# A change to a kernel

A Trainium2 kernel in raw Bass. Each change is traced through the code before it is run; then its result is given, and at the end why.

## The inputs

From the reference program:

~~~python
D_MODEL = 1024
BATCH = 1
SEQ = 256
DEPTH = 2
N_META = 16
BLOCK = 128
SSD_HEADS = 8
SSD_HEAD_DIM = 64
SSD_D = SSD_HEADS * SSD_HEAD_DIM
SSD_GROUPS = 2
SSD_STATE = 64
SSD_CONV = 4
SSD_CONV_DIM = SSD_D + 2 * SSD_GROUPS * SSD_STATE
FOX_HEADS = 4
FOX_HEAD_DIM = 64
FOX_D = FOX_HEADS * FOX_HEAD_DIM
MLA_HEADS = 4
MLA_Q_LORA = 256
MLA_KV_LORA = 128
MLA_NOPE = 64
MLA_ROPE = 32
MLA_V = 64
MLA_D = MLA_HEADS * MLA_V
ROPE_THETA = 10000.0
D_MIX = SSD_D + FOX_D + MLA_D
IN_SIZES = [SSD_D, SSD_CONV_DIM, SSD_HEADS,
            FOX_D, FOX_D, FOX_D, FOX_HEADS,
            MLA_Q_LORA, MLA_KV_LORA, MLA_ROPE]
N_IN = sum(IN_SIZES)
IN_SPLITS = [int(s) for s in np.cumsum(IN_SIZES)[:-1]]
D_FF = 2816
ALPHA = (2 * DEPTH) ** 0.25
BETA = (8 * DEPTH) ** -0.25
EPS = 1e-5
POOL_WIDTH = D_MODEL // 4
FOURIER_WIDTH = D_MODEL // 4
ATTN_WIDTH = D_MODEL // 2
POOL_WINDOWS = (2, 4, 8, 16)
N_POOL_GROUPS = len(POOL_WINDOWS)
POOL_GROUP_DIM = POOL_WIDTH // N_POOL_GROUPS
def setup_inputs(seed=0):
    out = dict(first_inputs(seed))
    for name, value in second_inputs(seed + 1).items():
        if name != "x":
            out[name + "_2"] = value
    return out
def setup_inputs(seed=0):
    import zlib
    import numpy as np
    out = dict(_drawn_inputs(seed))
    spreads = {}
    factors = {'conv_b': 3.887,
     'd_skip': 8.0,
     'ssd_norm_g': 5.646,
     'mla_q_norm_g': 8.0,
     'mla_kv_norm_g': 8.0,
     'lam_k1_2': 5.152,
     'lam_k2_2': 8.0}
    for name, (base, spread) in spreads.items():
        noise = np.random.default_rng([zlib.crc32(name.encode()), seed]).standard_normal(out[name].shape)
        drawn = base * np.exp(spread * noise) if base else spread * noise
        out[name] = __import__('jax').numpy.asarray(drawn.astype(out[name].dtype))
    for name, factor in factors.items():
        out[name] = (out[name] * factor).astype(out[name].dtype)
    return out
~~~

## The kernel

This version passes the check below. Parts that the changes do not touch are left out, as marked.

~~~python
from contextlib import ExitStack
import numpy as np
import concourse.bass as bass
from concourse import mybir
F32 = mybir.dt.float32
F32R = mybir.dt.float32r
ALU = mybir.AluOpType
ACT = mybir.ActivationFunctionType
AX_X = mybir.AxisListType.X
P = 128
D = 1024
KD = D // P
DEPTH = 2
SEQ = 256
N_META = 16
T1 = SEQ + N_META
T2 = SEQ
N1 = T1 + 2
X_PITCH = 288
# ... lines 20 to 35 left out
MISC, CKV, CQ0, XBC0, Z0 = 0, 1, 2, 4, 15
FQ, FK, FV = (10, 13), (11, 14), (12, 19)
# ... lines 38 to 47 left out
TRI = [0, 272, 416]
TRI_W = [T1 - t for t, _ in TILES]
QTILES = [(0, N_META), (N_META, P), (N_META + P, P)]
# ... lines 51 to 56 stand in the diff
PT_K1, PT_META, PT_END1, PT_END2, PT_W = 2 * P, 3 * P, 3 * P + N_META, 3 * P + N_META + 48, 4 * P
P1 = {}
_n = 0
# ... lines 60 to 72 left out
PRM_W = max(P1_W, P2_W)
# ... lines 74 to 79 left out
for _name, _w in (("ident", 128), ("onesD", 128), ("ones256", 128), ("ones128", 128), ("eps1", 1), ("eps2", 1), ("one", 1),
                  ("after", 432), ("tri", 432), ("rot", 128), ("rep", 128), ("reprot", 128), ("cos", T1), ("sin", T1),
# ... lines 82 to 89 left out
def shape_constants():
# ... lines 91 to 96 left out
    put("ones256", np.full((P, P), 1.0 / 256))
    put("ones128", np.full((P, P), 1.0 / 128))
# ... lines 99 to 149 left out
        self.sem, self.per_layer, self.start = sem, per_layer, start
    def at(self, layer, n):
        return layer * self.per_layer + (n + self.start)
def build(nc, hidden0, w_up, w_down, w_in1, w_out1, w_in2, w_out2, prm1, prm2, consts, out):
    with ExitStack() as ctx:
# ... lines 155 to 158 left out
        def signal(name, per_layer, start=0):
            return Signal(sem(name), per_layer, start)
# ... lines 161 to 164 left out
        x_hi_all = sb("x_hi", [P, KD * X_PITCH], F32R)
        sb("gap1", [P, 96])
        x_lo_all = sb("x_lo", [P, KD * X_PITCH], F32R)
        sb("gap2", [P, 16])
        rstd = sb("rstd", [P, T1])
        h = sb("h", [P, KD, T1])
        pj = sb("pj", [P, IN1, T1])
        PLAIN_HALF = KD * X_PITCH + 96
        PLAIN_AT, PLAIN_W = 640, PLAIN_HALF + KD * X_PITCH
        assert 2 * T1 <= PLAIN_AT and PLAIN_AT + PLAIN_W <= IN1 * T1
        plain = nc.alloc_sbuf_tensor_at("plain", [P, PLAIN_W], F32R, offset=nc.sbuf_base - (IN1 * T1 - PLAIN_AT) * 4)
        silu = sb("silu", [P, 2, T1])
        prod = sb("prod", [P, 2, T1])
        prm = sb("prm", [P, PRM_W])
# ... lines 179 to 182 left out
        neg_mean = sb("neg_mean", [P, T1])
# ... lines 184 to 191 left out
        ps = ctx.enter_context(nc.psum_tensor("ps", [P, 8, 512], F32))
# ... lines 193 to 203 left out
        def con(name, w=128, rows=slice(0, P)):
            return cst[rows, CC[name]:CC[name] + w]
# ... lines 206 to 209 left out
        x_hi, x_lo = chunks(x_hi_all, KD, X_PITCH), chunks(x_lo_all, KD, X_PITCH)
# ... lines 211 to 286 left out
        proj_scaled = signal("proj_scaled", IN1)
        proj_ready = signal("proj_ready", IN1)
        rows_u = signal("rows_u", 1)
# ... lines 290 to 295 stand in the diff
        kr_raw = signal("kr_raw", 1)
        kr_ready = signal("kr_ready", 1)
        uq_done = signal("uq_done", 1)
        ukv_done = signal("ukv_done", 1)
        qn_ready = signal("qn_ready", 1)
        kv_ready = signal("kv_ready", 1)
        qrot_done = signal("qrot_done", 1)
        qr_ready = signal("qr_ready", 1)
# ... lines 304 to 316 left out
        yz_ready = signal("yz_ready", 4)
# ... lines 318 to 358 left out
        xc = take(6, T1)
# ... lines 360 to 364 left out
        cqn = take(3, T1)
        qn = take(2, T1)
        qr = take(T1)
        kn = take(2, T1)
        kr = take(T1)
        qraw = take(T1)
# ... lines 371 to 376 left out
        rot_t = prob.rearrange("p a w -> p (a w)")[:, 3 * T1:5 * T1].rearrange("p (a t) -> p a t", a=2)
        lat_sq = prob.rearrange("p a w -> p (a w)")[:, 0:3 * T1].rearrange("p (a t) -> p a t", a=3)
# ... lines 379 to 414 left out
        wcol, wblk = small[:, 64:68], small[:, 68:68 + IN1]
# ... lines 416 to 424 left out
        IN_BANKS, PAIR_BANK, T_BANK = 3, 3, 5
# ... lines 426 to 431 left out
        block = ctx.enter_context(nc.Block())
        @block.sync
        def _(sp):
# ... lines 435 to 459 left out
            def load_part(k0, k1, landed):
                dst = raw[:, 0, 0:2 * W_NARROW].rearrange("p (u w) -> p u w", u=2)[:, :, k0 * P:k1 * P]
                src = w_up[0].rearrange("p (u w) -> p u w", u=2)[:, :, k0 * P:k1 * P]
                sp.dma_start(dst, src).then_inc(landed, 16)
# ... lines 464 to 476 left out
            for c, (k0, k1) in enumerate(OUT_PARTS):
                sp.wait_ge(out_ready, c + 1)
                sp.dma_start(out[:, k0:k1, :], pj[:, k0:k1, 0:T2]).then_inc(stored, 16)
            sp.wait_ge(stored, 16 * len(OUT_PARTS))
        @block.tensor
        def _(pe):
# ... lines 483 to 488 left out
            def narrow_unit(turn, j, u, dst, T, xs=None):
                xa, xb = xs or x_of(T)
                pe.wait_ge(lo_done, turn * 4 + (2 * j + u + 1))
                for k in range(KD):
                    c = u * W_NARROW + k * P
                    last = three(dst, j, slice(c, c + P), xa[:, k, 0:T], xb[:, k, 0:T], k == 0, k == KD - 1)
                last.then_inc(unit_used, 1)
            def first_pair(turn, event, bank, T, xs=None, before={}, order=range(KD), ready=x_ready):
                xa, xb = xs or x_of(T)
                pe.wait_ge(lo_done, turn * 4 + 2)
                for n, k in enumerate(order):
                    if n in before:
                        before[n]()
                    pe.wait_ge(ready, event * KD + (n + 1))
# ... lines 503 to 582 left out
            def level_variance(norm, T):
# ... lines 584 to 586 left out
                mm(ps[:, 7, 0:T], con("onesD"), squares[KD - 1][:, 0:T], start=False, stop=True).then_inc(square_mean, 1)
            def mean(norm, T):
                pe.wait_ge(h_summed, norm + 1)
                mm(ps[:, 6, 0:T], con("onesD"), h_sum[:, 0:T], start=True, stop=False)
                pe.wait_ge(resid_ready, norm * KD + (KD + CREDIT))
                mm(ps[:, 6, 0:T], con("onesD"), h[:, KD - 1, T1 - T:T1], start=False, stop=True).then_inc(mean_ready, 1)
            def mean_square(sums, last_square, n_squares, T):
                pe.wait_ge(sq_summed, sums)
                mm(ps[:, 7, 0:T], con("onesD"), sq_sum[:, 0:T], start=True, stop=False)
                pe.wait_ge(last_square, n_squares)
                mm(ps[:, 7, 0:T], con("onesD"), pj[:, 2 * KD - 1, 0:T], start=False, stop=True).then_inc(var_ready, 1)
            def rms_mean_square(norm):
                mean_square(norm + 3 * DEPTH, rms_sq, norm * KD + KD, T2)
            def first_square(k):
                pe.wait_ge(rms_sq, k + 1)
                last = mm(ps[:, 7, 0:T2], con("onesD"), y_squares[:, k, :], start=k == 0, stop=k == KD - 1)
# ... lines 603 to 625 left out
            def out_proj(turn0, event, resid, T, xs, bank, before={}, order=range(KD)):
                pe.wait_ge(resid_ready, resid * KD + CREDIT)
                first_pair(turn0, event, bank, T, xs, before, order)
                for m in range(2, KD):
# ... lines 630 to 647 stand in the diff
                    mm(ps[:, 3, 0:T1], con("rep", rows=slice(0, ROPE)), krope, start=True, stop=True)
                    mm(ps[:, 4, 0:T1], con("reprot", rows=slice(0, ROPE)), krope, start=True, stop=True)\
                        .then_inc(kr_raw.sem, 1)
# ... lines 651 to 657 left out
                def up_queries():
                    pe.wait_ge(cqn_ready.sem, cqn_ready.at(l, 1))
                    pe.wait_ge(tokrow_ready.sem, tokrow_ready.at(l, 1))
# ... lines 661 to 667 stand in the diff
                    for b in range(2):
                        c = P1["ukv"] + P * b
                        mm(ps[:, 5 + b, 0:T1], prm[:, c:c + P], cqn[:, 2, :], start=True, stop=True)
                    c = P1["ukv"] + 2 * P
                    for i, (t, n) in enumerate(TILES[0:2]):
                        mm(ps[0:n, 7, 256 * i:256 * i + 256], cqn[:, 2, t:t + n], prm[:, c:c + 256], start=True, stop=True)
                    t, n = TILES[2]
                    for b in range(2):
                        last = mm(ps[0:n, 5 + b, T1:T1 + P], cqn[:, 2, t:t + n], prm[:, c + P * b:c + P * b + P],
                                  start=True, stop=True)
# ... lines 678 to 684 stand in the diff
                    for i, (t, n) in enumerate(TILES):
                        for c in range(4):
                            last = tr(ps[0:n, X_BANK[i], P * c:P * c + P], xc[:, c, t:t + n], ident)
                        last.then_inc(xs_t.sem, 1)
                def ssd_g():
                    pe.wait_ge(tok_ready.sem, tok_ready.at(l, 2))
                    for i, (t, n) in enumerate(TILES):
                        for g in range(2):
                            rows = slice(64 * g, 64 * g + 64)
                            last = mm(ps[0:n, T_BANK + g, TRI[i]:TRI[i] + TRI_W[i]], xc[rows, 4, t:t + n], xc[rows, 5, t:T1],
                                      start=True, stop=True)
                    last.then_inc(g_ready.sem, 1)
                def ssd_y(c):
# ... lines 698 to 701 left out
                    if c == 2:
                        pe.wait_ge(proj_scaled.sem, proj_scaled.at(l, 18))
# ... lines 704 to 714 left out
                def ssd_sums():
                    pe.wait_ge(proj_scaled.sem, proj_scaled.at(l, 19))
                    pe.wait_ge(y_taken.sem, y_taken.at(l, 4))
                    for g in range(2):
                        pe.wait_ge(sqy_ready.sem, sqy_ready.at(l, g + 1))
                        for c in range(2):
                            last = mm(ps[:, YSS_BANK[g], 0:T1], con("ones256"), ssd_sq[g][:, c, :], start=c == 0, stop=c == 1)
                    last.then_inc(yss_ready.sem, 1)
                def fox_values(c):
                    pe.wait_ge(proj_ready.sem, proj_ready.at(l, FV[c] + 1))
# ... lines 725 to 731 left out
                def att_s(pair):
                    if pair == 0:
                        pe.wait_ge(kr_ready.sem, kr_ready.at(l, 1))
                        pe.wait_ge(qr_ready.sem, qr_ready.at(l, 1))
# ... lines 736 to 738 left out
                    if fox:
                        pe.wait_ge(proj_ready.sem, proj_ready.at(l, FK[half] + 1))
                    heads = (2 * pair, 2 * pair + 1)
                    order = (2, 1, 0)[:3 - Q_FIRST[l]]
                    def dst(i, e):
# ... lines 744 to 765 left out
                def att_t(pair):
# ... lines 767 to 773 left out
                    for e in range(2):
                        bank, p = T_BANK + e, prob[:, (2 * pair + e) % 4, :]
# ... lines 776 to 778 left out
                    for e in range(2):
                        bank, p = T_BANK + e, prob[:, (2 * pair + e) % 4, :]
# ... lines 781 to 854 left out
            def mixer2(l, turn0, event, norm):
                def block(i):
                    if i >= IN_BANKS:
                        pe.wait_ge(proj2_ready.sem, proj2_ready.at(l, i - IN_BANKS + 1))
                    narrow_unit(turn0 + i // 4, (i // 2) % 2, i % 2, ps[:, i % IN_BANKS, 0:T2], T2)
                def feature_sums():
# ... lines 861 to 865 left out
                    mm(ps[:, 6, 510:512], con("ccos"), pj[:, F0:F0 + 2, 0], start=True, stop=True).then_inc(pq_done.sem, 1)
# ... lines 867 to 934 left out
                def att_o(hh):
# ... lines 936 to 943 left out
                    dst = ps[:, O2_BANK[hh], 256 * (hh % 2):256 * (hh % 2) + T2]
# ... lines 945 to 1028 left out
        def _(act):
            fn = nc.scalar.activation
            def hi_unit(j, u, width):
                c = slice(u * width, (u + 1) * width)
                fn(w_hi[:, j, c], raw[:, j, c], ACT.Copy).then_inc(hi_done, 1)
# ... lines 1034 to 1053 left out
            def first_cast(it, j, T):
# ... lines 1055 to 1057 left out
                fn(hid_of(T)[0][:, f, 0:T], src, ACT.Copy).then_inc(first_casts, 1)
            def up(q, turn0, T, crossing=False):
                def turn(it, next_width):
# ... lines 1061 to 1064 left out
                    for j in range(2):
# ... lines 1066 to 1068 left out
                        fn(silu[:, j, 0:T], silu[:, j, 0:T], ACT.Silu).then_inc(silu_done, 1)
# ... lines 1070 to 1080 left out
            def high(table, gain, k, T, N):
                fn(x_of(N)[0][:, k, 0:T], h[:, k, T1 - T:T1], ACT.Identity, scale=par(table, gain, k)).then_inc(xh_ready, 1)
            def square(norm, resid, m, T):
                act.wait_ge(resid_ready, resid * KD + (m + 1 + CREDIT))
                if isinstance(m, int):
                    dst, src = pj[:, KD + m, 0:T], h[:, m, T1 - T:T1]
                else:
                    dst, src = pj[:, bass.ds(m + KD, 1), 0:T], h[:, bass.ds(m, 1), T1 - T:T1]
                fn(dst, src, ACT.Square).then_inc(rms_sq, 1)
            def closing_gain(k):
                fn(pj[:, k, 0:T2], h[:, k, T1 - T2:T1], ACT.Identity, scale=par(P2, "nextg", k)).then_inc(gained, 1)
# ... lines 1092 to 1139 left out
            def root(number, T, eps):
# ... lines 1141 to 1143 left out
                fn(rstd[:, 0:T], std[:, 0, 0:T], ACT.Exp, scale=-0.5).then_inc(std_ready, 1)
# ... lines 1145 to 1147 left out
            def plain_high(gain, k, T):
                fn(plain_hi[:, k, 0:T], h[:, k, T1 - T:T1], ACT.Identity, scale=plain_par(gain, k)).then_inc(plain_high_done, 1)
# ... lines 1150 to 1185 left out
            def level_norm(norm, next_turn, T):
# ... lines 1187 to 1193 left out
                fn(rstd[:, 0:T], std[:, 0, 0:T], ACT.Exp, scale=-0.5).then_inc(std_ready, 1)
            def level_up(q, turn0, level, T):
# ... lines 1196 to 1199 left out
                def pair(it, j, width):
# ... lines 1201 to 1205 left out
                    fn(silu[:, j, 0:T], silu[:, j, 0:T], ACT.Silu, bias=wcol[:, 2 * j:2 * j + 1]).then_inc(silu_done, 1)
# ... lines 1207 to 1211 left out
                    fn(hid_of(T)[0][:, f, 0:T], prod[:, j:j + 1, 0:T], ACT.Copy).then_inc(cast_done, 1)
# ... lines 1213 to 1222 left out
            def before_mixer_down(turn0, norm, T):
                for m in range(KD):
                    last = m == KD - 1
                    split_next(turn0 + m // 2, m % 2, W_NARROW if last else W_WIDE)
                    if last:
                        for n, name in enumerate(("ln1b", "ln1g")):
                            fn(x_hi[:, :, T + n:T + n + 1], par(P1, name, 0, KD).rearrange("p (k a) -> p k a", a=1), ACT.Copy)
# ... lines 1230 to 1236 left out
            def crossing_norm(norm, next_turn, T):
                act.wait_ge(mean_ready, norm + 1)
                fn(neg_mean[:, 0:T], ps[:, 6, 0:T], ACT.Copy, scale=-1.0).then_inc(mean_negated, 1)
# ... lines 1240 to 1242 left out
                fn(std[:, 0, 0:T], std[:, 1, 0:T], ACT.Ln, bias=con("eps1", 1))
                act.drain()
                fn(rstd[:, 0:T], std[:, 0, 0:T], ACT.Exp, scale=-0.5).then_inc(std_ready, 1)
            def crossing_up(q, turn0, T):
                for k in range(KD):
                    act.wait_ge(normed, k + 1)
                    c = h[:, k, T1 - T:T1]
                    if k % 2 == 1:
                        fn(c, c, ACT.Identity, scale=par(P1, "ln3g", k), bias=par(P1, "ln3b", k))
# ... lines 1252 to 1262 left out
                for j in range(2):
                    act.wait_ge(gate_ready, q * NF + (j + 1))
                    fn(silu[:, j, 0:T], silu[:, j, 0:T], ACT.Silu).then_inc(silu_done, 1)
                hi_unit(0, 1, W_NARROW)
                for j in range(2):
                    first_cast(0, j, T)
            def mixer1(l, turn0):
                def weights(unit):
# ... lines 1271 to 1277 stand in the diff
                    act.drain()
                    fn(row_l[ROWS, :], row_l[ROWS, :], ACT.Exp, scale=-1.0)
                    fn(acoef[ROWS, :], par(P1, "alog", rows=ROWS), ACT.Exp)
                    act.drain()
                    fn(row_l[ROWS, :], row_l[ROWS, :], ACT.Ln, bias=con("one", 1, ROWS)).then_inc(rows_ln.sem, 1)
                def latent_squares():
                    act.drain()
                    fn(lat_sq, pj[:, CKV:CKV + 3, :], ACT.Square).then_inc(mla_sq.sem, 1)
                def latent_rstd():
                    act.wait_ge(mla_ss.sem, mla_ss.at(l, 1))
                    fn(std[:, :, :], ps[:, 5:7, 0:T1], ACT.Ln, bias=con("eps1", 1))
                    act.drain()
                    fn(std[:, :, :], std[:, :, :], ACT.Exp, scale=-0.5).then_inc(mla_rstd.sem, 1)
                def seed(c):
                    act.drain()
                    fn(xc[:, c, :], pj[:, XBC0 + c, :], ACT.Identity, bias=par(P1, "convb", c),
# ... lines 1294 to 1301 stand in the diff
                    fn(xc, xc, ACT.Silu).then_inc(xc_ready.sem, 1)
                    load_log_exp()
# ... lines 1304 to 1310 stand in the diff
                        act.wait_ge(tokrow_ready.sem, tokrow_ready.at(l, 1))
                        act.wait_ge(spread, (l + 1) * 16 * len(TILES))
                    for e in range(2):
# ... lines 1314 to 1319 left out
                def exps(n_):
                    act.wait_ge(nm_ready.sem, nm_ready.at(l, n_ + 1))
                    s = n_ % 4
                    for i, (t, n) in list(enumerate(QTILES))[Q_FIRST[l]:]:
# ... lines 1324 to 1326 left out
                def pt_copy(pair):
# ... lines 1328 to 1330 left out
                    fn(ptr[:, :, 0:PT_META], ps[:, T_BANK:T_BANK + 2, 0:PT_META], ACT.Copy)
                    c = slice(PT_META if Q_FIRST[l] == 0 else PT_END1, PT_W)
                    fn(ptr[0:N_META, :, c], ps[0:N_META, T_BANK:T_BANK + 2, c], ACT.Copy).then_inc(pt_ready.sem, 1)
                def o_high(pair):
# ... lines 1335 to 1339 left out
                    src = cqn[:, pair, T1 - T:T1] if pair < 3 else ps[:, O_BANK[pair], T1 - T:T1]
                    fn(x_hi[:, O_SLOT[pair], 0:T], src, ACT.Copy).then_inc(cat_hi.sem, 1)
                def ssd_squares(g):
                    act.wait_ge(yz_ready.sem, yz_ready.at(l, 2 * g + 2))
                    fn(ssd_sq[g][:], xc[:, 2 * g:2 * g + 2, :], ACT.Square).then_inc(sqy_ready.sem, 1)
                def ssd_rstd():
                    act.wait_ge(yss_ready.sem, yss_ready.at(l, 1))
                    for g in range(2):
                        fn(std[:, g, :], ps[:, YSS_BANK[g], 0:T1], ACT.Ln, bias=con("eps1", 1))
# ... lines 1349 to 1355 left out
                def ssd_high(c):
                    act.wait_ge(ssd_cat.sem, ssd_cat.at(l, c + 1))
                    fn(x_hi[:, SSD_SLOT + c, 0:OUT_T[l]], pj[:, c, T1 - OUT_T[l]:T1], ACT.Copy).then_inc(cat_hi.sem, 1)
# ... lines 1359 to 1437 left out
            def mixer2(l, turn0):
                def weights(unit):
                    turn, j, u = turn0 + unit // 4, (unit // 2) % 2, unit % 2
                    act.wait_ge(raw_landed[j], turn * 16 + 16)
                    act.wait_ge(unit_used, turn0 * 4 + (unit - 3 + START))
                    hi_unit(j, u, W_NARROW)
# ... lines 1444 to 1448 left out
                def f_tokens():
                    act.wait_ge(pq_done.sem, pq_done.at(l, 1))
                    fn(first_row, ps[:, 6, 510:512], ACT.Copy)
                    fn(pq, ps[:, 5, :].rearrange("p (e d) -> p e d", e=4), ACT.Copy).then_inc(pq_ready.sem, 1)
# ... lines 1453 to 1458 left out
                def fourier_high():
                    act.wait_ge(f3_done.sem, f3_done.at(l, 1))
                    fn(cat_hi2[:, 2:4, :], halves(6), ACT.Copy).then_inc(cat2_hi.sem, 2)
                def a_tokens():
                    act.wait_ge(a_t.sem, a_t.at(l, 1))
                    fn(atok, halves(7), ACT.Copy).then_inc(a_tok.sem, 1)
                def window_means():
                    act.wait_ge(pm_done.sem, pm_done.at(l, 1))
                    fn(poolm, halves(5), ACT.Copy).then_inc(pm_ready.sem, 1)
# ... lines 1468 to 1484 left out
                def at_copy(hh):
# ... lines 1486 to 1488 left out
                    fn(attn_t[:, hh % 2, :, :], halves(T2_BANK), ACT.Copy).then_inc(at2_ready.sem, 1)
# ... lines 1490 to 1500 left out
                def att_high(hh):
                    act.wait_ge(att_cat.sem, att_cat.at(l, hh + 1))
                    fn(cat_hi2[:, 4 + hh, :], pj[:, Q[hh], 0:T2], ACT.Copy).then_inc(cat2_hi.sem, 1)
# ... lines 1504 to 1549 left out
            def opening(landed, k0, k1, done, pieces):
                act.wait_ge(landed, 16)
                for u in range(2):
                    fn(first_part(w_hi, u, k0, k1), first_part(raw, u, k0, k1), ACT.Copy).then_inc(done, 1)
                for i in pieces:
                    act.wait_ge(h_in[i], 16)
                    for k in range(*H_PIECES[i]):
                        fn(x_hi[:, k, 0:T1], h[:, k, :], ACT.Copy).then_inc(xh_first, 1)
# ... lines 1558 to 1604 left out
        def _(dve):
# ... lines 1606 to 1618 left out
            def up(q, turn0, T, *last_waits, crossing=False):
                ha, hb = hid_of(T)
                def take(it, j):
                    gate, upb, half = ps[:, 2 * j, :], ps[:, 2 * j + 1, :], prod[:, j, 0:T]
                    dve.wait_ge(unit_used, turn0 * 4 + it * 4 + (2 * j + 1 + START))
                    v.tensor_tensor(silu[:, j, 0:T], gate[:, 0:T], rstd[:, 0:T], ALU.mult).then_inc(gate_ready, 1)
# ... lines 1625 to 1693 left out
            def resid(alpha, m, bank, T):
                c = slice(m, m + 1) if isinstance(m, int) else bass.ds(m, 1)
                dst = h[:, c, T1 - T:T1]
                v.scalar_tensor_tensor(out=dst, in0=dst, scalar=alpha, in1=ps[:, bank:bank + 1, 0:T],
                                       op0=ALU.mult, op1=ALU.add).then_inc(resid_ready, 1)
# ... lines 1699 to 1709 left out
            def level_down(turn0, T, gains, offsets, after=None):
                crossing = after and after[1] == "crossg"
                for m in range(KD):
# ... lines 1713 to 1729 left out
                    v.scalar_tensor_tensor(out=c, in0=ps[:, 4 + m % 2, 0:T], scalar=0.5, in1=c,
                                           op0=ALU.mult, op1=ALU.add).then_inc(resid_ready, 1)
# ... lines 1732 to 1759 left out
            def level_up(q, turn0, level, T):
                ha, hb = hid_of(T)
                def pair(it, j, width):
# ... lines 1763 to 1768 left out
                    v.tensor_tensor(silu[:, j, 0:T], silu[:, j, 0:T], rstd[:, 0:T], ALU.mult).then_inc(gate_ready, 1)
# ... lines 1770 to 1773 left out
                    v.scalar_tensor_tensor(out=half, in0=neg_mean[:, 0:T], scalar=upb[:, T + 1:T + 2],
                                           in1=upb[:, 0:T], op0=ALU.mult, op1=ALU.add).then_inc(up_free, 1)
# ... lines 1776 to 1779 left out
                    v.scalar_tensor_tensor(out=half, in0=half, scalar=wcol[:, 2 * j + 1:2 * j + 2], in1=silu[:, j, 0:T],
                                           op0=ALU.add, op1=ALU.mult).then_inc(prod_ready, 1)
# ... lines 1782 to 1840 left out
            def before_mixer_down(l, turn0, T, gains=None, offsets=None):
                for m in range(KD):
# ... lines 1843 to 1862 left out
                    if gains:
                        v.scalar_tensor_tensor(out=c, in0=ps[:, 4 + m % 2, 0:T], scalar=0.5, in1=c,
                                               op0=ALU.mult, op1=ALU.add).then_inc(resid_ready, 1)
# ... lines 1866 to 1885 left out
            def crossing_up(turn0, T):
# ... lines 1887 to 1893 left out
                def level(j):
# ... lines 1895 to 1901 left out
                    v.scalar_tensor_tensor(out=half, in0=neg_mean[:, 0:T], scalar=upb[:, T + 1:T + 2],
                                           in1=upb[:, 0:T], op0=ALU.mult, op1=ALU.add).then_inc(up_free, 1)
# ... lines 1904 to 1908 left out
                def finish(j):
                    half = prod[:, j, 0:T]
                    for dst, n in ((silu[:, j, 0:T], 2 * j), (half, 2 * j + 1)):
                        last = v.scalar_tensor_tensor(out=dst, in0=dst, scalar=wcol[:, n:n + 1], in1=rstd[:, 0:T],
                                                      op0=ALU.add, op1=ALU.mult)
# ... lines 1914 to 1930 left out
            def mixer1(l, turn0):
                def row_arguments():
                    dve.wait_ge(proj_ready.sem, proj_ready.at(l, MISC + 1))
                    v.tensor_scalar(row_u[ROWS, :], pj[ROWS, MISC, :], par(P1, "rowbias", rows=ROWS),
                                    par(P1, "rowsign", rows=ROWS), ALU.add, ALU.mult).then_inc(rows_u.sem, 1)
                def row_sums():
                    dve.wait_ge(rows_ln.sem, rows_ln.at(l, 1))
                    v.scalar_tensor_tensor(out=row_sp[ROWS, :], in0=row_u[ROWS, :], scalar=0.0, in1=row_l[ROWS, :],
                                           op0=ALU.max, op1=ALU.add)
# ... lines 1940 to 1942 left out
                    v.tensor_tensor_scan(row_cum[ROWS, :], con("one", 1, ROWS).broadcast_to([P - ROW0, T1]),
                                         row_u[ROWS, :], 0.0, ALU.mult, ALU.add).then_inc(rows_ready.sem, 1)
                def latents():
                    dve.wait_ge(mla_rstd.sem, mla_rstd.at(l, 1))
                    for b in range(3):
                        src, gain = (CQ0 + b, par(P1, "qg", b)) if b < 2 else (CKV, par(P1, "kvg"))
# ... lines 1949 to 1962 stand in the diff
                    v.tensor_copy(vmla[:, 0:2, :], ps[:, 7, :].rearrange("p (a b) -> p a b", a=2))
                    v.tensor_copy(vmla[0:16, 2, :].rearrange("p (a b) -> p a b", a=2), ps[0:16, 5:7, T1:T1 + P])\
# ... lines 1965 to 1971 stand in the diff
                        last = v.scalar_tensor_tensor(out=xc[:, c, d:T1], in0=pj[:, XBC0 + c, 0:T1 - d],
                                                      scalar=par(P1, "convw", CONV * c + CONV - 1 - d),
                                                      in1=xc[:, c, d:T1], op0=ALU.mult, op1=ALU.add)
# ... lines 1975 to 1985 left out
                def token_inputs(i):
# ... lines 1987 to 1989 left out
                        .rearrange("p r (b o) -> p r b o", o=1).broadcast_to([n, 4, 2, HD])
                    v.tensor_tensor(xtok[0:n, i, :].rearrange("p (r b d) -> p r b d", r=4, b=2),
                                    ps[0:n, X_BANK[i], :].rearrange("p (r b d) -> p r b d", r=4, b=2), steps, ALU.mult)\
# ... lines 1993 to 2004 stand in the diff
                    dve.wait_ge(g_ready.sem, g_ready.at(l, 1))
                    full, rest = slice(0, TRI[2]), slice(TRI[2], S_W)
                    tri = con("tri", S_W)
# ... lines 2008 to 2021 left out
                def skip(c):
                    dve.wait_ge(y_ready.sem, y_ready.at(l, c + 1))
                    v.scalar_tensor_tensor(out=xc[:, c, :], in0=xc[:, c, :], scalar=par(P1, "dskip", c),
                                           in1=ps[:, Y_BANK[c], 0:T1], op0=ALU.mult, op1=ALU.add).then_inc(y_taken.sem, 1)
# ... lines 2026 to 2032 stand in the diff
                    v.tensor_copy(vfox[0:16, 2, P * c:P * c + P], ps[0:16, V_BANK, 2 * P:3 * P]).then_inc(vf_ready.sem, 1)
                def output(pair):
                    dve.wait_ge(o_ready.sem, o_ready.at(l, pair + 1))
                    v.tensor_copy(cqn[:, pair, :], ps[:, O_BANK[pair], 0:T1]).then_inc(o_copied.sem, 1)
                def maxima(n_):
# ... lines 2038 to 2041 left out
                    for i, (t, n) in list(enumerate(QTILES))[Q_FIRST[l]:]:
                        c = slice(S_COL[i], S_COL[i] + KEYS[i])
                        last = v.tensor_tensor_reduce(out=prob[0:n, s, c], in0=ps[0:n, PAIR_BANK + n_ % 2, c],
                                                      in1=con("after", S_W)[0:n, c],
                                                      scale=-(FOX_SCALE if n_ // 2 % 2 else MLA_SCALE), scalar=3.0e38,
                                                      op0=ALU.add, op1=ALU.min, accum_out=nmax1[0:n, s, i:i + 1])
                    last.then_inc(nm_ready.sem, 1)
                def normalise(n_):
# ... lines 2050 to 2053 left out
                    for i, (t, n) in list(enumerate(QTILES))[Q_FIRST[l]:]:
# ... lines 2055 to 2058 left out
                def o_low(pair):
                    dve.wait_ge(cat_hi.sem, cat_hi.at(l, O_SLOT[pair] + 1))
                    T, k = OUT_T[l], O_SLOT[pair]
                    src = cqn[:, pair, T1 - T:T1] if pair < 3 else ps[:, O_BANK[pair], T1 - T:T1]
                    v.tensor_tensor(x_lo[:, k, 0:T], src,
                                    x_hi[:, k, 0:T].bitcast(F32), ALU.subtract).then_inc(x_ready, 1)
                def ssd_low(c):
                    dve.wait_ge(cat_hi.sem, cat_hi.at(l, SSD_SLOT + c + 1))
                    T, k = OUT_T[l], SSD_SLOT + c
                    v.tensor_tensor(x_lo[:, k, 0:T], pj[:, c, T1 - T:T1], x_hi[:, k, 0:T].bitcast(F32), ALU.subtract)\
                        .then_inc(x_ready, 1)
                def ssd_norm(c):
                    v.scalar_tensor_tensor(out=pj[:, c, :], in0=xc[:, c, :], scalar=par(P1, "ssdg", c),
# ... lines 2072 to 2109 left out
                weights(14)
                scale(12)
                weights(15)
# ... lines 2113 to 2122 stand in the diff
                weights(17)
                masked_g()
                normalise(2)
# ... lines 2126 to 2240 left out
                def weights(unit):
                    lo_unit(turn0 + unit // 4, (unit // 2) % 2, unit % 2, W_NARROW)
# ... lines 2243 to 2295 left out
            v.memset(rstd[:], 1.0).then_inc(ones_set, 1)
# ... lines 2297 to 2361 left out
            for k0, k1 in OUT_PARTS:
                dve.wait_ge(gained, k1)
                part = pj[:, k0:k1, 0:T2]
                v.tensor_tensor(part, part, rstd[:, 0:T2].rearrange("p (a t) -> p a t", a=1).broadcast_to([P, k1 - k0, T2]),
                                ALU.mult).then_inc(out_ready, 1)
        @block.gpsimd
        def _(pool):
            def sum_chunks(dst, chunk, ready, before, done, T):
                for k in range(1, KD - 1):
                    pool.wait_ge(ready, before + (k + 1))
                    last = nc.gpsimd.tensor_tensor(dst[:, 0:T], chunk(0) if k == 1 else dst[:, 0:T], chunk(k), ALU.add)
# ... lines 2373 to 2375 left out
            def level_sums(norm, T):
                for k in range(1, KD - 1):
                    pool.wait_ge(resid_ready, norm * KD + (k + 1 + CREDIT))
                    one = nc.gpsimd.tensor_tensor(h_sum[:, 0:T], h[:, 0, T1 - T:T1] if k == 1 else h_sum[:, 0:T],
                                                  h[:, k, T1 - T:T1], ALU.add)
# ... lines 2381 to 2383 left out
                    two = nc.gpsimd.tensor_tensor(sq_sum[:, 0:T], squares[0][:, 0:T] if k == 1 else sq_sum[:, 0:T],
                                                  squares[k][:, 0:T], ALU.add)
# ... lines 2386 to 2388 left out
            def rms_norm_sums(norm):
                sum_chunks(sq_sum, lambda k: pj[:, KD + k, 0:T2], rms_sq, norm * KD, sq_summed, T2)
            def fold_tokens(l):
                pool.wait_ge(proj2_ready.sem, proj2_ready.at(l, F0 + 2))
# ... lines 2393 to 2398 stand in the diff
                    pool.wait_ge(spread, l * 16 * len(TILES))
                for e, row in enumerate(ROW_GROUP):
                    nc.gpsimd.dma_start(row_copy[:, e, :], row_cum[row:row + SSD_HEADS // 2, :]).then_inc(rows_copied, 16)
# ... lines 2402 to 2406 left out
            def residual(l):
                for n in range(KD + 1):
                    pool.wait_ge(proj_scaled.sem, proj_scaled.at(l, min(RESID_BLOCK + n, IN1)))
                    if n < KD:
                        nc.gpsimd.tensor_tensor(h[:, n, :], h[:, n, :], neg_mean[:], ALU.add)
                    if n > 0:
                        nc.gpsimd.tensor_tensor(h[:, n - 1, :], h[:, n - 1, :], rstd[:], ALU.mult).then_inc(h_scaled, 1)
# ... lines 2414 to 2417 left out
            for l in range(DEPTH):
                T = OUT_T[l]
                if l > 0:
# ... lines 2421 to 2426 stand in the diff
                level_sums(l * 3 + 2, T)
            pool.wait_ge(rms_sq, KD)
            for n, (dst, src, w) in enumerate(CONST_PARTS):
                pool.wait_ge(hid_ready, 2 * DEPTH * NF + CONST_PAIR + CONST_STEP * n)
                nc.gpsimd.dma_start(cst[:, dst:dst + w], consts[:, src:src + w]).then_inc(consts_in, 16)
            for l in range(DEPTH):
                pool.wait_ge(prm_free, l + 1)
                nc.gpsimd.dma_start(prm[:, 0:P2_W], prm2[l]).then_inc(prm_in, 16)
# ... lines 2435 to 2446 left out
def kernel(**inputs):
# ... lines 2448 to 2460 left out
    for l in range(DEPTH):
        w = a["w_in"][l]
        z, xbc, dt, fq, fk, fv, fr, cq, ckv, kr = np.split(w, np.cumsum([512, 768, 8, 256, 256, 256, 4, 256, 128])
                                                           .tolist(), axis=1)
        misc = np.zeros((D, P), f32)
        misc[:, 0:ROPE] = kr
# ... lines 2467 to 2492 left out
        last = l == DEPTH - 1
# ... lines 2494 to 2536 left out
~~~

## The check

Each version is built for the chip and then run in the instruction-level simulator with its race detector on. The run must end, and the outputs must be finite and agree with the reference within bounds. A version can fail by a data race, a semaphore race, a deadlock, NaN or inf, wrong values, a read of memory that it has not written, or a refusal by the build. The simulator fills memory that was never written with NaN and refuses most reads of bytes that still belong to an earlier tile. The race detector takes semaphore waits and drains, with what follows from them, as order. Queue order serves between TensorE's matmuls and transposes, except in the row-tile case below; on another engine it does not order a compute instruction's write after an earlier compute instruction's read, whatever the distance. It also counts as data races, when nothing orders them, two engines on one PSUM bank and 32-partition quadrant, reads included; two matmuls from different row tiles of one tiling mode into one bank and quadrant; and two Pool instructions in which different Q7 cores both read or both write the same 16 partitions, the cores being counted from each operand's start partition. A wait on an engine's compute instruction covers its earlier compute instructions. Most reads of SBUF or PSUM bytes last written under another tensor's name are refused, padding included.

## Change 1, to the kernel above

~~~diff
--- before.py
+++ after.py
@@ -51,6 +51,9 @@
 OUT_T = [T1, T2]
 Q_FIRST = [0, 1]
 RESID_BLOCK = 12
+QUERY_BLOCKS = (*FQ, *range(Z0, Z0 + 4))
+def first_token(l, i):
+    return N_META * Q_FIRST[l] if i in QUERY_BLOCKS else 0
 KEYS = [t + n for t, n in QTILES]
 S_COL = [0, KEYS[0], KEYS[0] + KEYS[1]]
 S_W = sum(KEYS)
@@ -290,6 +293,7 @@
         rows_ln = signal("rows_ln", 1)
         rows_ready = signal("rows_ready", 1)
         mla_sq = signal("mla_sq", 1)
+        mla_sum = signal("mla_sum", 1)
         mla_ss = signal("mla_ss", 1)
         mla_rstd = signal("mla_rstd", 1)
         cqn_ready = signal("cqn_ready", 1)
@@ -630,18 +634,21 @@
                     pe.wait_ge(resid_ready, resid * KD + (m - 1 + CREDIT))
                     narrow_unit(turn0 + m // 4, (m // 2) % 2, m % 2, ps[:, bank + m % 2, 0:T], T, xs)
             def mixer1(l, turn0, event):
+                m0 = first_token(l, FQ[0])
                 def block(i):
                     if i >= IN_BANKS:
                         pe.wait_ge(proj_scaled.sem, proj_scaled.at(l, i - IN_BANKS + 1))
-                    narrow_unit(turn0 + i // 4, (i // 2) % 2, i % 2, ps[:, i % IN_BANKS, 0:N1], N1)
+                    m = first_token(l, i)
+                    narrow_unit(turn0 + i // 4, (i // 2) % 2, i % 2, ps[:, i % IN_BANKS, 0:N1 - m], N1 - m,
+                                (x_hi[:, :, m:N1], x_lo[:, :, m:N1]))
                 def blocks(first, last):
                     for i in range(first, last + 1):
                         block(i)
                 def latent_sums():
                     pe.wait_ge(mla_sq.sem, mla_sq.at(l, 1))
-                    mm(ps[:, 5, 0:T1], con("ones256"), lat_sq[:, 1, :], start=True, stop=False)
-                    mm(ps[:, 5, 0:T1], con("ones256"), lat_sq[:, 2, :], start=False, stop=True)
-                    mm(ps[:, 6, 0:T1], con("ones128"), lat_sq[:, 0, :], start=True, stop=True).then_inc(mla_ss.sem, 1)
+                    mm(ps[:, 6, 0:T1], con("ones128"), lat_sq[:, 0, :], start=True, stop=True)
+                    pe.wait_ge(mla_sum.sem, mla_sum.at(l, 1))
+                    mm(ps[:, 5, 0:T1], con("ones256"), lat_sq[:, 1, :], start=True, stop=True).then_inc(mla_ss.sem, 1)
                 def rotary_key():
                     pe.wait_ge(proj_ready.sem, proj_ready.at(l, MISC + 1))
                     krope = pj[0:ROPE, MISC, :]
@@ -661,7 +668,7 @@
                     for b in range(3):
                         for k in range(2):
                             c = P1["uq"] + 384 * k + P * b
-                            last = mm(ps[:, 5 + b, 0:T1], prm[:, c:c + P], cqn[:, k, :], start=k == 0, stop=k == 1)
+                            last = mm(ps[:, 5 + b, m0:T1], prm[:, c:c + P], cqn[:, k, m0:T1], start=k == 0, stop=k == 1)
                     last.then_inc(uq_done.sem, 1)
                 def up_keys_values():
                     pe.wait_ge(qn_ready.sem, qn_ready.at(l, 1))
@@ -678,7 +685,7 @@
                     last.then_inc(ukv_done.sem, 1)
                 def rotate_queries():
                     pe.wait_ge(kv_ready.sem, kv_ready.at(l, 1))
-                    mm(ps[:, 5, 0:T1], con("rot"), qraw, start=True, stop=True).then_inc(qrot_done.sem, 1)
+                    mm(ps[:, 5, m0:T1], con("rot"), qraw[:, m0:T1], start=True, stop=True).then_inc(qrot_done.sem, 1)
                 def token_inputs():
                     pe.wait_ge(xc_ready.sem, xc_ready.at(l, 1))
                     pe.wait_ge(qr_ready.sem, qr_ready.at(l, 1))
@@ -1271,7 +1278,8 @@
                     hi_next(turn0 * 4 + unit)
                 def bias(i):
                     act.wait_ge(proj_scaled.sem, proj_scaled.at(l, i + 1))
-                    fn(pj[:, i, :], pj[:, i, :], ACT.Identity, bias=wblk[:, i:i + 1]).then_inc(proj_ready.sem, 1)
+                    kept_tokens = pj[:, i, first_token(l, i):T1]
+                    fn(kept_tokens, kept_tokens, ACT.Identity, bias=wblk[:, i:i + 1]).then_inc(proj_ready.sem, 1)
                 def rows():
                     act.wait_ge(rows_u.sem, rows_u.at(l, 1))
                     fn(row_l[ROWS, :], row_u[ROWS, :], ACT.Abs)
@@ -1294,8 +1302,9 @@
                        scale=par(P1, "convw", CONV * c + CONV - 1)).then_inc(conv_seed.sem, 1)
                 def queries():
                     act.wait_ge(uq_done.sem, uq_done.at(l, 1))
-                    fn(qn, ps[:, 5:7, 0:T1], ACT.Copy)
-                    fn(qraw, ps[:, 7, 0:T1], ACT.Copy).then_inc(qn_ready.sem, 1)
+                    m0 = first_token(l, FQ[0])
+                    fn(qn[:, :, m0:T1], ps[:, 5:7, m0:T1], ACT.Copy)
+                    fn(qraw[:, m0:T1], ps[:, 7, m0:T1], ACT.Copy).then_inc(qn_ready.sem, 1)
                 def silus():
                     act.drain()
                     act.wait_ge(conv_done.sem, conv_done.at(l, 1))
@@ -1304,7 +1313,8 @@
                 def gates():
                     for i in range(Z0, Z0 + 4):
                         act.wait_ge(proj_scaled.sem, proj_scaled.at(l, i + 1))
-                        fn(pj[:, i, :], pj[:, i, :], ACT.Silu, bias=wblk[:, i:i + 1]).then_inc(proj_ready.sem, 1)
+                        kept_tokens = pj[:, i, first_token(l, i):T1]
+                        fn(kept_tokens, kept_tokens, ACT.Silu, bias=wblk[:, i:i + 1]).then_inc(proj_ready.sem, 1)
                     load_log_exp()
                 def decay_pair(pair):
                     if pair == 0:
@@ -1949,14 +1959,14 @@
                         last = v.scalar_tensor_tensor(out=cqn[:, b, :], in0=pj[:, src, :], scalar=gain,
                                                       in1=std[:, b // 2, :], op0=ALU.mult, op1=ALU.mult)
                     last.then_inc(cqn_ready.sem, 1)
-                def rotate(dst, plain, bank, ready):
-                    v.tensor_tensor(rot_t[:, 0, :], plain, con("cos", T1), ALU.mult)
-                    v.tensor_tensor(rot_t[:, 1, :], ps[:, bank, 0:T1], con("sin", T1), ALU.mult)
+                def rotate(dst, plain, bank, ready, m):
+                    v.tensor_tensor(rot_t[:, 0, m:T1], plain[:, m:T1], con("cos", T1)[:, m:T1], ALU.mult)
+                    v.tensor_tensor(rot_t[:, 1, m:T1], ps[:, bank, m:T1], con("sin", T1)[:, m:T1], ALU.mult)
                     dve.drain()
-                    v.tensor_tensor(dst, rot_t[:, 0, :], rot_t[:, 1, :], ALU.add).then_inc(ready.sem, 1)
+                    v.tensor_tensor(dst[:, m:T1], rot_t[:, 0, m:T1], rot_t[:, 1, m:T1], ALU.add).then_inc(ready.sem, 1)
                 def rotary_key():
                     dve.wait_ge(kr_raw.sem, kr_raw.at(l, 1))
-                    rotate(kr, ps[:, 3, 0:T1], 4, kr_ready)
+                    rotate(kr, ps[:, 3, 0:T1], 4, kr_ready, 0)
                 def keys_values():
                     dve.wait_ge(ukv_done.sem, ukv_done.at(l, 1))
                     v.tensor_copy(kn, ps[:, 5:7, 0:T1])
@@ -1965,7 +1975,7 @@
                         .then_inc(kv_ready.sem, 1)
                 def rotary_queries():
                     dve.wait_ge(qrot_done.sem, qrot_done.at(l, 1))
-                    rotate(qr, qraw, 5, qr_ready)
+                    rotate(qr, qraw, 5, qr_ready, first_token(l, FQ[0]))
                 def convolution(c):
                     dve.wait_ge(conv_seed.sem, conv_seed.at(l, c + 1))
                     for d in range(1, CONV):
@@ -1993,12 +2003,13 @@
                         .then_inc(tok_ready.sem, 1)
                 def scale(i):
                     dve.wait_ge(unit_used, turn0 * 4 + (i + 1 + START))
-                    block = ps[:, i % IN_BANKS, :]
-                    v.tensor_copy(wblk[:, i:i + 1], block[:, T1:T1 + 1])
-                    v.scalar_tensor_tensor(out=pj[:, i, :], in0=neg_mean[:], scalar=block[:, T1 + 1:T1 + 2],
-                                           in1=block[:, 0:T1], op0=ALU.mult, op1=ALU.add)
+                    m = first_token(l, i)
+                    block, kept_tokens = ps[:, i % IN_BANKS, 0:N1 - m], pj[:, i, m:T1]
+                    v.tensor_copy(wblk[:, i:i + 1], block[:, T1 - m:T1 - m + 1])
+                    v.scalar_tensor_tensor(out=kept_tokens, in0=neg_mean[:, m:T1], scalar=block[:, T1 - m + 1:T1 - m + 2],
+                                           in1=block[:, 0:T1 - m], op0=ALU.mult, op1=ALU.add)
                     dve.drain()
-                    v.tensor_tensor(pj[:, i, :], pj[:, i, :], rstd[:], ALU.mult).then_inc(proj_scaled.sem, 1)
+                    v.tensor_tensor(kept_tokens, kept_tokens, rstd[:, m:T1], ALU.mult).then_inc(proj_scaled.sem, 1)
                 def weights(unit):
                     lo_next(turn0 * 4 + unit)
                 def masked_g():
@@ -2026,7 +2037,8 @@
                 def gate(c):
                     dve.drain()
                     dve.wait_ge(proj_ready.sem, proj_ready.at(l, Z0 + 4))
-                    v.tensor_tensor(xc[:, c, :], xc[:, c, :], pj[:, Z0 + c, :], ALU.mult).then_inc(yz_ready.sem, 1)
+                    m = first_token(l, Z0)
+                    v.tensor_tensor(xc[:, c, m:T1], xc[:, c, m:T1], pj[:, Z0 + c, m:T1], ALU.mult).then_inc(yz_ready.sem, 1)
                 def fox_values(c):
                     dve.wait_ge(vf_t.sem, vf_t.at(l, c + 1))
                     v.tensor_copy(vfox[:, 0:2, P * c:P * c + P], ps[:, V_BANK, 0:2 * P].rearrange("p (a b) -> p a b", a=2))
@@ -2113,10 +2125,10 @@
                 maxima(2)
                 maxima(3)
                 scale(13)
-                weights(16)
                 token_inputs(0)
                 token_inputs(1)
                 token_inputs(2)
+                weights(16)
                 normalise(0)
                 normalise(1)
                 scale(14)
@@ -2393,6 +2405,9 @@
                 early_half, late_half = pj[:, F0:F0 + 2, 1:P + 1], pj[:, F0:F0 + 2, T2 - 1:P - 1:-1]
                 nc.gpsimd.tensor_tensor(fold[:, 0, :, :], early_half, late_half, ALU.add)
                 nc.gpsimd.tensor_tensor(fold[:, 1, :, :], early_half, late_half, ALU.subtract).then_inc(folded.sem, 1)
+            def latent_sum(l):
+                pool.wait_ge(mla_sq.sem, mla_sq.at(l, 1))
+                nc.gpsimd.tensor_tensor(lat_sq[:, 1, :], lat_sq[:, 1, :], lat_sq[:, 2, :], ALU.add).then_inc(mla_sum.sem, 1)
             def spread_rows(l):
                 pool.wait_ge(rows_ready.sem, rows_ready.at(l, 1))
                 if l > 0:
@@ -2421,6 +2436,7 @@
                     pool.wait_ge(prm1_free, l)
                 nc.gpsimd.dma_start(prm[:, 0:P1_W], prm1[l]).then_inc(prm_in, 16)
                 level_sums(l * 3, T1)
+                latent_sum(l)
                 spread_rows(l)
                 residual(l)
                 level_sums(l * 3 + 1, T)
~~~

### Trace

1. Hunks in order.
- `first_token(l, i)`: 16 when l = 1 and i is in {10, 13, 15, 16, 17, 18}, else 0.
- New signal `mla_sum`, 1 per layer.
- PE `block(i)`: narrowed to N1 − m columns, with x sliced from m.
- PE `latent_sums`: bank 6 first, then a wait on `mla_sum`, then one matmul into bank 5.
- PE `up_queries` (banks 5 to 7) and `rotate_queries` (bank 5): columns m0:T1.
- ACT `bias`, `queries`, `gates`: columns from m.
- DVE `rotate`, `scale`, `gate`: columns from m.
- DVE order: `weights(16)` moves after `token_inputs(2)`.
- Pool `latent_sum(l)`: `lat_sq[:,1] += lat_sq[:,2]`, placed between `level_sums` and `spread_rows`.

2. Block columns. T1 = 272, N1 = 274. For l = 1, i = 10, PE writes `ps[:, 1, 0:258]` from x columns 16:274. PSUM column j holds x column j + 16. `scale` reads `block[:, 256:257]` (x column 272), `block[:, 257:258]` (x column 273) and `block[:, 0:256]` into `pj[:, 10, 16:272]` with `neg_mean[:, 16:272]` and `rstd[:, 16:272]`. These match the old T1 and T1+1 columns. For l = 0, m = 0 and every slice equals the old one. In `narrow_unit`, `xa[:, k, 0:T]` with T = 258 covers the 258-wide slice exactly. The x offset is 64 bytes, a multiple of the 4-byte element, and the width stays even. Blocks 0 and 1 are not query blocks, so `first_pair` is unaffected.

3. Query chain at l = 1. `up_queries` writes banks 5 to 7, columns 16:272. `queries` copies the same columns to `qn` and `qraw`. `rotate_queries` reads `qraw[:, 16:272]`, and `rotate` reads bank 5 at 16:272 with `cos` and `sin` at 16:272. Positions agree throughout. `rotary_key` passes m = 0, and `plain[:, 0:T1]` of `ps[:, 3, 0:T1]` is unchanged. Each k == 0 matmul still has start set, one group per bank.

4. Who reads the skipped 16 columns? `qn`, `qr`, `pj[:,10]` and `pj[:,13]` are scored per query tile: `order = (2, 1, 0)[:3 - Q_FIRST[l]]` gives (2, 1) at l = 1, so QTILES[0] = (0, 16) is dropped. The score matmul lines are left out. For the z blocks, `gate` now reads only 16:272. `ssd_squares` reads `xc[:, 2g:2g+2, :]` in full. Columns 0:16 there were written at l = 1 by `skip(c)` over the full width, so they are written, finite and ungated. The `ones256` sum, Ln, Exp and `ssd_norm` work column by column, and `ssd_high` takes `pj[:, c, T1 - OUT_T[l]:T1]` = 16:272, so ungated columns do not reach the output. The ACT read stays ordered: `yz_ready` comes from `gate`, which begins with `dve.drain()` after `skip`.

5. Does `plain` make a skipped column a foreign-name read? `plain` starts at element 640 of `pj` and spans 2400 + 2304 = 4704 elements, up to 5344, that is blocks 2 to 19. So `pj[:,10,0:16]` and similar may hold bytes last written as `plain`. By step 4 no printed mixer1 line reads them. Later printed users of `pj` blocks KD+m write first (`square` writes `pj[:, KD + m, 0:T]`), and later phases use T2 columns that they produce themselves. The printed lines show no stale read.

6. Value of the latent sum. `lat_sq` = squares of `pj[:, 1:4]`: index 0 is CKV, 1 and 2 are CQ. ones256·(s1 + s2) equals the old two-matmul sum up to rounding. `latent_rstd` reads banks 5:7 after `mla_ss`, which now sits on the bank 5 matmul, the last one issued. The Trainium skill, "TensorE: Matmul & The Clock Gate", states that matmuls complete in program order, so the bank 6 result is covered as well.

7. Counts on `mla_sum`. Pool increments once per layer. PE waits `at(0,1)` = 1 and `at(1,1)` = 2. The layer 1 increment follows `mla_sq` = 2, which ACT raises only in layer 1, after it waited `mla_ss` = 1, which follows PE's wait on 1. Each wait has one increment that meets it. `mla_sq` gains a second waiter with the same values.

8. Ordering of the Pool access. It reads and writes `lat_sq` after `pool.wait_ge(mla_sq...)`. PE meanwhile reads only `lat_sq[:, 0, :]`, flat columns 0:272 of `prob`, while Pool touches 272:816. PE reads index 1 after `mla_sum`. Later writers of `prob` (`maxima`) formerly needed to follow PE's reads of indices 1 and 2, by way of `mla_ss`, `mla_rstd` and `latents` on DVE. That chain now includes Pool through `mla_sum`, since the `mla_ss` matmul is behind that wait. `rot_t` occupies 816:1360 and does not overlap. All operands are SBUF fp32 starting at partition 0, legal on GpSimd, and each core keeps its own 16 partitions. The Pool neighbours write `h_sum`, `sq_sum`, `row_copy` and `decays`, none in `prob`.

9. Can the Pool position deadlock? Pool blocks on `mla_sq` before `spread_rows`. `mla_sq` needs ACT's `latent_squares`, which needs blocks 1 to 3 biased. ACT's printed wait on `spread` is in `decay_pair`. The row transposes behind `tokrow_ready` and the ACT call order are left out. `up_queries` follows the latent chain, and `decay_pair(0)` waits `tokrow_ready` and `spread`. A cycle needs ACT, or DVE `scale(1..3)`, to wait on Pool's spread before the squares; no printed line does so. In the other direction, PE needs Pool to finish `level_sums(l * 3, T1)`, whose sums feed the norm that precedes the projection, so Pool is free by then. `residual(l)` waits first for `proj_scaled.at(l, 12)`, from `scale(11)`, and comes later in Pool's order, which puts it behind `latent_sum` without a back edge.

10. Moving `weights(16)`. It now runs after `token_inputs(0..2)`, which need `xs_t` from PE's `token_inputs`. A cycle arises only if PE runs `block(16)`, which waits `lo_done`, before its transposes. `block(16)` also waits `proj_scaled.at(l, 14)`, raised by `scale(13)`, earlier in DVE order. `block(17)` waits `at(l, 15)`, from `scale(14)`, which already followed `token_inputs`. PE's order of `block(16)` against `token_inputs` and the exact unit that `lo_next` prepares are left out. On ACT, `hi_next` and `silus` (`xc_ready`) share a queue; `lo_done` is consumed by PE in the printed lines, not by ACT. The `lo_done` count order is unchanged: 15, 16, 17. Could the move remove an order? Here moving `weights(16)` later delays its increment of `lo_done`, which PE's `narrow_unit` itself waits for, and `token_inputs` touches `xtok`, `tok_dt` and the X banks, not the weight buffers.

11. Weighing. The slices agree in steps 2 and 3, the skipped columns have no printed reader, and the new semaphore counts are exact. The riskiest new access is Pool's in-place write of `lat_sq[:, 1, :]`, closed before by `pool.wait_ge(mla_sq.sem, ...)` and after by `pe.wait_ge(mla_sum.sem, ...)`. The residual risks are a cycle through the moved `weights(16)` and a read of skipped columns, both decided by lines left out. The forecast is a pass.

Verdict before the run: it passes the check (chance of passing: 77 in 100).

### Result

The version passed the check. It also gave the right result on a Trainium2 chip.

## Why change 1 passed

A near version read memory that it had not written, or went out of bounds:

~~~text
RuntimeError: Attempt to read data for sbuf tensor pj (id: 16) accessed memory that's potentially conflicting with
  - plain_49 (line 178, 
~~~

From that version to this one:

~~~diff
--- before.py
+++ after.py
@@ -52,5 +52,5 @@
 Q_FIRST = [0, 1]
 RESID_BLOCK = 12
-QUERY_BLOCKS = (CQ0, CQ0 + 1, *FQ, *range(Z0, Z0 + 4))
+QUERY_BLOCKS = (*FQ, *range(Z0, Z0 + 4))
 def first_token(l, i):
     return N_META * Q_FIRST[l] if i in QUERY_BLOCKS else 0
@@ -635,5 +635,5 @@
                     narrow_unit(turn0 + m // 4, (m // 2) % 2, m % 2, ps[:, bank + m % 2, 0:T], T, xs)
             def mixer1(l, turn0, event):
-                m0 = first_token(l, CQ0)
+                m0 = first_token(l, FQ[0])
                 def block(i):
                     if i >= IN_BANKS:
@@ -1303,5 +1303,5 @@
                 def queries():
                     act.wait_ge(uq_done.sem, uq_done.at(l, 1))
-                    m0 = first_token(l, CQ0)
+                    m0 = first_token(l, FQ[0])
                     fn(qn[:, :, m0:T1], ps[:, 5:7, m0:T1], ACT.Copy)
                     fn(qraw[:, m0:T1], ps[:, 7, m0:T1], ACT.Copy).then_inc(qn_ready.sem, 1)
@@ -1976,5 +1976,5 @@
                 def rotary_queries():
                     dve.wait_ge(qrot_done.sem, qrot_done.at(l, 1))
-                    rotate(qr, qraw, 5, qr_ready, first_token(l, CQ0))
+                    rotate(qr, qraw, 5, qr_ready, first_token(l, FQ[0]))
                 def convolution(c):
                     dve.wait_ge(conv_seed.sem, conv_seed.at(l, c + 1))
@@ -2038,5 +2038,6 @@
                     dve.drain()
                     dve.wait_ge(proj_ready.sem, proj_ready.at(l, Z0 + 4))
-                    v.tensor_tensor(xc[:, c, :], xc[:, c, :], pj[:, Z0 + c, :], ALU.mult).then_inc(yz_ready.sem, 1)
+                    m = first_token(l, Z0)
+                    v.tensor_tensor(xc[:, c, m:T1], xc[:, c, m:T1], pj[:, Z0 + c, m:T1], ALU.mult).then_inc(yz_ready.sem, 1)
                 def fox_values(c):
                     dve.wait_ge(vf_t.sem, vf_t.at(l, c + 1))
~~~

The risk was a column that the change stops writing but a later line still reads. `plain` is allocated over `pj` from element 640 for 4704 elements, blocks 2 to 19, so a column of `pj` that `scale(i)` skips can still hold bytes last written as `plain`. The check's rule refuses such a read, and the near version's message names this pair: `pj` against `plain_49`.

That version listed `CQ0, CQ0 + 1` in `QUERY_BLOCKS`, so at l = 1 blocks 2 and 3 lost columns 0:16, while `latent_squares` reads `pj[:, CKV:CKV + 3, :]` and `latents` reads `pj[:, src, :]` in full. Block 2's columns are elements 544:560, below 640; block 3's are 816:832, inside `plain`. Its `gate` also read `pj[:, Z0 + c, :]` in full, with blocks 15 to 18 trimmed. The message, as far as it is printed, names no instruction; `latent_squares` is likely first, `gate` later (not run separately). Before the change, the full-width write in `scale` protected both reads.

Two lines keep this version right: `QUERY_BLOCKS = (*FQ, *range(Z0, Z0 + 4))` leaves blocks 1 to 3 fully written, and `gate` reads `pj[:, Z0 + c, m:T1]`. Blocks 10 and 13 lose only the tile that `order = (2, 1, 0)[:3 - Q_FIRST[l]]` drops.

The trace in hindsight. Steps 4 and 5 decided it: they placed `plain` over blocks 2 to 19 (640 + 4704 = 5344) and matched each trimmed block with its readers, including the narrowed `gate`. The trace did not state that the full-width read in `latent_squares` is safe because blocks 2 and 3 are outside `QUERY_BLOCKS`, the point where the near version likely broke. Step 4 rested on left-out score matmuls, steps 9 and 10 on left-out call orders. The pass settles those doubts for this build: no read of a skipped column is refused or spoils the output, and neither `latent_sum` nor the moved `weights(16)` closes a cycle.

To carry over. When a change narrows the columns written into blocks of a tensor that shares its bytes with another named tensor, list every reader of each narrowed block, including reads that span several blocks such as `pj[:, CKV:CKV + 3, :]`, and confirm each is narrowed alike.
